# HGRN layer, pooling layer and two MLPs over prompt and sample tokens

A Trainium2 kernel in Tile, and a series of changes to it. Each change is traced through the code, then its result is given.

Every weight chunk is loaded by DMA, split into a high and a low F32R part, mostly in tag "s", and multiplied in three passes over eight 128-wide slices. `_Mix` interleaves generators with these products: a full product calls `tick()` four times, and each generator resumes after the number of ticks it yields, so the yields fix where its instructions stand in the code. For eight heads the HGRN part projects gate, query and value, builds decayed keys and queries at levels 1, 4 and 16, gathers scores in one tile `A`, and carries the state through `S`, while `samples` handles eight single-step tokens. Tile tracks data dependencies in code order and releases a slot when all accessors of its tile are done; `manual_schedule` additionally keeps the named engines in code order. The output projection, the first MLP, the windowed pooling layer and the second MLP follow, working on `x` in place.

## The inputs

The reference program's inputs, by name, type and shape:

~~~text
x_prompt: float32 [1, 512, 1024]
x_sample: float32 [8, 1, 1024]
state_hgrn: float32 [1, 8, 8, 128, 128]
state_pool: float32 [1, 8, 15, 1024]
hgrn_norm: float32 [1, 1024]
hgrn_w_in: float32 [1, 1024, 4096]
hgrn_lb: float32 [2, 1024]
hgrn_onorm: float32 [1, 1024]
hgrn_w_out: float32 [1, 1024, 1024]
pool_norm: float32 [1, 1024]
pool_w: float32 [1, 4, 256, 256]
pool_scale: float32 [1, 1024]
mlp_norm: float32 [2, 1024]
mlp_up: float32 [2, 1024, 4096]
mlp_down: float32 [2, 4096, 1024]
final_norm: float32 [1024]
~~~

## The kernel

This version passes the check below.

~~~python
from contextlib import ExitStack
import numpy as np
import concourse.bass as bass
import concourse.tile as tile
from concourse import mybir
F32 = mybir.dt.float32
F32R = mybir.dt.float32r
U8 = mybir.dt.uint8
AF = mybir.ActivationFunctionType
ALU = mybir.AluOpType
PSUM = bass.MemoryType.PSUM
P = 128
D = 1024
NT = D // P
L = 512
NB = 8
T = L + NB
HT = T // 2
H = 8
NJ = L // P
NS = NB + 1
FF = 4096
NF = FF // P
G = 8
GATED = 5
AGAIN = 3
SOON = 3
SUMS = 2
SLOTS = 24
EXTRA = 2
DEPTH = 2
FIRST_STEPS = (6, 2, 1, 1, 2, 3, 2, 2)
STEPS, NEXT_STEPS, LAST_STEPS = (6, 2, 2, 2, 2, 2, 3, 2), (5, 2, 1, 1, 2, 2, 3, 2), (3, 2, 2, 1, 1, 1, 2, 1)
SAMPLE, LAST_SAMPLE = (4, 4, 4, 1, 1), (5, 2, 3, 0, 1)
STATE = (7, 4)
EARLY = 2
WARM = 14
HIST = 15
EPS = 1e-6
QS = float(P) ** -0.5
WINS = (2, 4, 8, 16)
V_HN, V_LB0, V_LB1, V_ON, V_PN, V_PS, V_M0, V_M1, V_FN = (8 * i for i in range(9))
K_ID = 0
K_INV = K_ID + P
K_END = K_INV + 4 * 16
LEVELS = (1, 4, 16)
M_LEV = {b: 384 * i for i, b in enumerate(LEVELS)}
M_END = 384 * 3
def _constants():
    n = np.zeros((P, K_END), np.float32)
    n[:, K_ID:K_ID + P] = np.eye(P)
    for i, w in enumerate(WINS):
        n[:, K_INV + 16 * i:K_INV + 16 * i + 16] = 1.0 / np.minimum(w, np.arange(16) + 1)
    m = np.zeros((P, M_END), np.float32)
    s = np.arange(P)
    for b in LEVELS:
        blk = P // (4 * b)
        one = np.zeros((P, blk, 6, b), np.float32)
        for k in range(blk):
            for i, run in enumerate((0, 1, 2, 0, 1, 0)):
                one[(s // (4 * b) == k) & (s // b % 4 == run), k, i, :] = 1
        one = one.reshape(P, 192)
        m[:, M_LEV[b]:M_LEV[b] + 384] = np.concatenate([one, one], 1)
    return n, m
def _order():
    mlp0 = 4 * H + NT
    n = 2 * G * (NF // G)
    pool = mlp0 + n
    mlp1 = pool + 2
    down = pool - NT
    out = [(i, False) for i in range(down + 2)]
    out += [(pool + c, None) for c in range(2)]
    out += [(i, False) for i in range(down + 2, pool)]
    out += [(i, True) for i in range(down, down + AGAIN)]
    out += [(mlp1 + m, m > 2) for m in range(G)]
    out += [(mlp1 + G + m, True) for m in range(SOON)]
    out += [(mlp1 + m, m % 2 == 0) for m in range(G)]
    out += [(i, False) for i in range(mlp1 + G + SOON, mlp1 + n)]
    return out
class _Mix:
    def __init__(self):
        self.now = 0
        self.sides = []
        self.running = False
    def spawn(self, steps, delay=0):
        self.sides.append([self.now + delay, steps])
        if not self.running:
            self._run()
    def tick(self):
        self.now += 1
        self._run()
    def _run(self):
        self.running = True
        for side in list(self.sides):
            while side[0] <= self.now:
                try:
                    side[0] = self.now + next(side[1])
                except StopIteration:
                    self.sides.remove(side)
                    break
        self.running = False
    def drain(self):
        while self.sides:
            self.tick()
def _kernel(ctx, tc, wall, xT, vec, kst, msk, s0, hist, y_o, sp_o, ss_o, pp_o, ps_o):
    nc = tc.nc
    ctx.enter_context(tc.manual_schedule(engines={mybir.EngineType.PE}))
    cp = ctx.enter_context(tc.tile_pool(name="const", bufs=1))
    rp = ctx.enter_context(tc.tile_pool(name="raw", bufs=3))
    sp = ctx.enter_context(tc.tile_pool(name="slots", bufs=SLOTS))
    pa = ctx.enter_context(tc.tile_pool(name="pa", bufs=2, space=PSUM))
    pr = ctx.enter_context(tc.tile_pool(name="pr", bufs=4, space=PSUM))
    mix = _Mix()
    taken = [0]
    extra = []
    lent = []
    def slot(shape, name):
        if extra and name in ("wh", "wl"):
            lent.append(extra.pop()(shape, F32R, name="wx", bufs=EXTRA))
            return lent[-1]
        taken[0] += 1
        assert taken[0] <= SLOTS, (name, taken)
        return sp.tile(shape, F32R, name=name, tag="s", bufs=SLOTS)
    def give(n):
        taken[0] -= n
    def free(w):
        for t in w:
            i = next((i for i, e in enumerate(lent) if e is t), None)
            if i is None:
                give(1)
            else:
                lent.pop(i)
                extra.append(mp.tile)
    def pair(name):
        t = slot([P, 2, T], name)
        return t[:, 0, :], t[:, 1, :]
    order = _order()
    raw, ahead, halved = [], [], [0]
    depth = [DEPTH]
    def load():
        if order:
            i, engine = order.pop(0)
            w = rp.tile([P, NT, P], F32, name="w")
            nc.sync.dma_start(w, wall[i].rearrange("p (k m) -> p k m", m=P))
            raw.append((w, engine))
    pool_w = []
    def split():
        w, engine = raw.pop(0)
        if engine is None:
            wh, wl = (pp.tile([P, NT, P], F32R, name=n, bufs=2) for n in ("poolwh", "poolwl"))
        else:
            wh, wl = slot([P, NT, P], "wh"), slot([P, NT, P], "wl")
        ks = slice(0, NT // 2), slice(NT // 2, NT)
        def low(wait):
            for k in ks:
                yield wait
                (nc.gpsimd if engine else nc.vector).tensor_tensor(wl[:, k], w[:, k], wh[:, k], op=ALU.subtract)
            halved[0] -= 1
        halved[0] += 1
        for k in ks:
            nc.scalar.copy(wh[:, k], w[:, k])
        mix.spawn(low(1 if mix.now > 16 and not engine and mix.now < 230 else 0))
        (pool_w if engine is None else ahead).append((wh, wl))
    def top_up():
        while raw and len(ahead) < depth[0] and taken[0] + 2 <= SLOTS + len(extra):
            split()
        while order and len(raw) < 2 and len(raw) + halved[0] < 3:
            load()
    def weights():
        while not ahead:
            split()
        got = ahead.pop(0)
        top_up()
        return got
    def tick():
        top_up()
        mix.tick()
    vt = cp.tile([P, 72], F32, name="vt")
    kt = cp.tile([P, K_END], F32, name="kt")
    x = cp.tile([P, NT, T], F32, name="x")
    ident = kt[:, K_ID:K_ID + P]
    nc.sync.dma_start(vt, vec)
    load()
    for i in range(NT):
        nc.sync.dma_start(x[:, i, :], xT[:, i, :])
    load()
    mean_w = cp.tile([P, P], F32, name="mean_w")
    nc.vector.memset(mean_w, 1.0 / D)
    head_w = cp.tile([P, P], F32, name="head_w")
    nc.vector.memset(head_w, 1.0 / P)
    eps_t = cp.tile([P, 1], F32, name="eps_t")
    nc.vector.memset(eps_t, EPS)
    lb = cp.tile([P, 8], F32, name="lb")
    lb1 = cp.tile([P, 8], F32, name="lb1")
    nlb1 = cp.tile([P, 8], F32, name="nlb1")
    lmax = cp.tile([P, 8], F32, name="lmax")
    le = cp.tile([P, 2, 8], F32, name="le")
    lsum = cp.tile([P, 8], F32, name="lsum")
    nc.vector.tensor_tensor(lmax, vt[:, V_LB0:V_LB0 + 8], vt[:, V_LB1:V_LB1 + 8], op=ALU.max)
    for i in range(2):
        nc.vector.tensor_tensor(le[:, i, :], vt[:, V_LB0 + 8 * i:V_LB0 + 8 * i + 8], lmax, op=ALU.subtract)
    nc.scalar.activation(le, le, AF.Exp)
    nc.scalar.activation(lmax[:, 0:1], eps_t, AF.Sqrt)
    nc.vector.tensor_tensor(lsum, le[:, 0, :], le[:, 1, :], op=ALU.add)
    nc.vector.reciprocal(lsum, lsum)
    nc.vector.tensor_tensor(lb, le[:, 0, :], lsum, op=ALU.mult)
    nc.vector.tensor_scalar(lb1, lb, -1.0, 1.0, op0=ALU.mult, op1=ALU.add)
    nc.vector.tensor_scalar(nlb1, lb1, -1.0, None, op0=ALU.mult)
    split()
    def halves(t):
        return t.rearrange("p (h n) -> p h n", h=2)
    def span(h):
        return slice(0, T) if h is None else slice(h * HT, (h + 1) * HT)
    def wide(t, h):
        return halves(t) if h is None else t[:, span(h)]
    def mm3(out, lhs, rhs, first, last):
        for n, (a, b) in enumerate(((0, 0), (0, 1), (1, 0))):
            for o, r in zip(out, rhs):
                nc.tensor.matmul(o, lhs[a], r[b], start=first and n == 0, stop=last and n == 2)
    def product(w, u, h=None):
        if h is None:
            acc = pa.tile([P, 2, 512], F32, name="acc")
            out, hs, step = [acc[:, 0, :HT], acc[:, 1, :HT]], (0, 1), 2
        else:
            acc = pr.tile([P, 512], F32, name="pr")
            out, hs, step = [acc[:, :HT]], (h,), 4
        for k in range(NT):
            mm3(out, [p[:, k, :] for p in w], [[p[:, span(i)] for p in u[k]] for i in hs], k == 0, k == NT - 1)
            if (k + 1) % step == 0:
                tick()
        return acc[:, :, :HT] if h is None else acc[:, :HT]
    def use(u, h=None):
        w = weights()
        acc = product(w, u, h)
        free(w)
        return acc
    def split_norm(u, i, g, h=None):
        gc = vt[:, g + i:g + i + 1]
        s = span(h)
        nc.scalar.activation(u[0][:, s], x[:, i, s], AF.Identity, scale=gc)
        nc.vector.scalar_tensor_tensor(u[1][:, s], x[:, i, s], gc, u[0][:, s], op0=ALU.mult, op1=ALU.subtract)
    def squares(state, pool, i, h=None, add_engine=None, apart=False):
        s = span(h)
        if "sum" not in state:
            state["sum"] = pool.tile([P, T], F32, name="sqs", bufs=SUMS)
            state["begun"] = set()
        new = not state["begun"] & ({h, None} if h is not None else {0, 1, None})
        state["begun"].add(h)
        sq = state["sum"] if new else pool.tile([P, T], F32, name="sq", bufs=2)
        nc.scalar.activation(sq[:, s], x[:, i, s], AF.Square)
        if apart:
            state["last"] = sq
        elif not new:
            (add_engine or nc.vector).tensor_tensor(state["sum"][:, s], state["sum"][:, s], sq[:, s], op=ALU.add)
    def rstd(r, state, pool, hs=(0, 1)):
        for h in hs:
            s = span(h)
            ps = pr.tile([P, 512], F32, name="pr")
            last = state.pop("last", None)
            nc.tensor.matmul(ps[:, :HT], mean_w, state["sum"][:, s], start=True, stop=last is None)
            if last is not None:
                nc.tensor.matmul(ps[:, :HT], mean_w, last[:, s], start=False, stop=True)
            t = pool.tile([P, HT], F32, name="Y" if pool is hp else "rs", bufs=6 if pool is hp else 2)
            nc.scalar.activation(t, ps[:, :HT], AF.Sqrt, bias=eps_t)
            nc.vector.reciprocal(r[:, s], t)
        yield 0
    hctx = ExitStack()
    hp = hctx.enter_context(tc.tile_pool(name="h", bufs=1))
    warm = hp.tile([P, NJ, P], F32, name="oT")[:, 0, :]
    nc.gpsimd.memset(warm, 0.0)
    ps = pr.tile([P, 512], F32, name="pr")
    for i in range(WARM):
        nc.tensor.matmul(ps[:, :P], warm, warm, start=True, stop=True)
    held = ExitStack()
    held.enter_context(tc.manual_schedule(engines={mybir.EngineType.PE, mybir.EngineType.DVE, mybir.EngineType.Activation}))
    uin, parts = [], []
    if True:
        for i in range(NT):
            uin.append(pair("u"))
            split_norm(uin[i], i, V_HN)
        split()
        for i, (n, b) in enumerate((("og", 1), ("z", 3), ("z", 3), ("sg", 2), ("sg", 2), ("f", 1), ("k", 1), ("gs", 1))):
            t = hp.tile([P, T], F32, name=n, bufs=b)
            parts.append(t)
            if i % 4 == 3:
                nc.vector.tensor_tensor(t, x[:, i, :], x[:, i, :], op=ALU.mult)
            else:
                nc.scalar.activation(t, x[:, i, :], AF.Square)
            if i % 2:
                nc.vector.tensor_tensor(t, t, parts[i - 1], op=ALU.add)
    load()
    mt = hp.tile([P, M_END], U8, name="mt")
    nc.sync.dma_start(kt, kst)
    for c in range(0, M_END, 384):
        mf = hp.tile([P, 384], F32, name="W", bufs=2)
        nc.sync.dma_start(mf, msk[:, c:c + 384])
        nc.gpsimd.tensor_copy(mt[:, c:c + 384], mf)
    v8 = cp.tile([P, H, NB], F32, name="v8")
    osm, gs8, og8, sq8 = (hp.tile([P, H, NS], F32, name=n) for n in ("osm", "gs8", "og8", "sq8"))
    A = hp.tile([P, NJ, P], F32, name="A")
    nc.gpsimd.memset(A, 0.0)
    half_w = hp.tile([P, NJ], F32, name="half_w")
    nc.gpsimd.memset(half_w, -0.5)
    ones = hp.tile([P, 1], F32, name="ones")
    nc.gpsimd.memset(ones, 1.0)
    on = [None] * H
    normed, came, whole = [], [], set()
    r1 = hp.tile([P, T], F32, name="r1")
    first = []
    def project():
        acc = first.pop(0) if first else [use(uin)]
        z = hp.tile([P, T], F32, name="z", bufs=3)
        for h, a in zip((None,) if len(acc) == 1 else (0, 1), acc):
            nc.vector.tensor_tensor(wide(z, h), a, wide(r1, h), op=ALU.mult)
        return z
    def gate_key(h, c):
        fz = early_z.pop(0) if early_z else project()
        sg = hp.tile([P, T], F32, name="sg", bufs=2)
        nc.scalar.activation(sg, fz, AF.Sigmoid)
        f = hp.tile([P, T], F32, name="f")
        nc.vector.tensor_scalar(f, sg, lb1[:, h:h + 1], lb[:, h:h + 1], op0=ALU.mult, op1=ALU.add)
        k = hp.tile([P, T], F32, name="k")
        nc.scalar.activation(k, sg, AF.Identity, scale=nlb1[:, h:h + 1], bias=lb1[:, h:h + 1])
        c.update(f=f, k=k, Y=[k], R=[f])
    def decay_keys(c):
        for b in LEVELS:
            n = L // b
            R = c["R"][-1]
            R2 = hp.tile([P, n // 2], F32, name=f"R{2 * b}")
            R4 = hp.tile([P, n // 4], F32, name=f"R{4 * b}", bufs=2)
            Y2 = hp.tile([P, L], F32, name="Y", bufs=6)
            nc.vector.tensor_tensor(R2, R[:, 0:n:2], R[:, 1:n:2], op=ALU.mult)
            decay(Y2, c["Y"][-1], R, b, 0)
            decay(Y2, Y2, R2, 2 * b, 0)
            nc.vector.tensor_tensor(R4, R2[:, 0::2], R2[:, 1::2], op=ALU.mult)
            c["Y"].append(Y2)
            c["R"].append(R4)
            yield 1
        R = c["R"][-1]
        Y2 = hp.tile([P, L], F32, name="Y", bufs=6)
        decay(Y2, c["Y"][-1], R, 64, 0)
        c["Y"].append(Y2)
        c["R128"] = hp.tile([P, NJ], F32, name="R128", bufs=2)
        nc.vector.tensor_tensor(c["R128"], R[:, 0::2], R[:, 1::2], op=ALU.mult)
    def runs(t, b, s=2):
        return t[:, :L].rearrange("p (k s b) -> p k s b", s=s, b=b)
    def times(out, a, R):
        nc.vector.tensor_tensor(out, a, R.unsqueeze(len(out.shape) - 1).broadcast_to(out.shape), op=ALU.mult)
    def decay(out, X, R, b, side):
        a, o = runs(X, b), runs(out, b)
        times(o[:, :, side, :], a[:, :, side, :], R[:, 1 - side:L // b:2])
        if X is not out:
            nc.scalar.copy(o[:, :, 1 - side, :], a[:, :, 1 - side, :])
    def query(c):
        qz = early_z.pop(0) if early_z else project()
        qg = hp.tile([P, T], F32, name="sg", bufs=2)
        nc.scalar.activation(qg, qz, AF.Sigmoid)
        q = c["q"] = hp.tile([P, 1 + T], F32, name="q", bufs=2)
        nc.gpsimd.memset(q[:, 0:1], 0.0)
        nc.vector.scalar_tensor_tensor(q[:, 1:], qz, QS, qg, op0=ALU.mult, op1=ALU.mult)
        c["X"], c["W"] = [q], []
        moving(c, 0)
    def moving(c, lev):
        b = LEVELS[lev]
        n = L // b
        R = c["R"][lev][:, :n].rearrange("p (k s) -> p k s", s=4)
        X = runs(c["X"][-1], b, 4)
        W = hp.tile([P, n // 4, 6, b], F32, name="W", bufs=2)
        X4 = hp.tile([P, L], F32, name="X", bufs=4)
        Xo = runs(X4, b, 4)
        nc.scalar.copy(W[:, :, 0:3, :], X[:, :, 1:4, :])
        times(W[:, :, 4, :], X[:, :, 3, :], R[:, :, 2])
        times(W[:, :, 3::2, :], W[:, :, 1::3, :], R[:, :, 1:2].broadcast_to([P, n // 4, 2]))
        nc.scalar.copy(Xo[:, :, 0, :], X[:, :, 0, :])
        times(Xo[:, :, 1, :], X[:, :, 1, :], R[:, :, 0])
        times(Xo[:, :, 2:4, :], W[:, :, 3::2, :], R[:, :, 0:1].broadcast_to([P, n // 4, 2]))
        c["X"].append(X4)
        c["W"].append(W)
    def level(c, lev):
        b = LEVELS[lev]
        Y = c["Y"][lev]
        Wf = c["W"][lev].rearrange("p k s b -> p (k s b)")
        Av = A.rearrange("p j (k s b) -> p (j k) s b", s=4, b=b)
        kk = L // b // 8
        mv = mt[:, M_LEV[b]:M_LEV[b] + 384].rearrange("p (k s b) -> p k s b", s=6, b=b)
        for jj in range(2):
            ps = pr.tile([P, 512], F32, name="pr")
            for j in range(2):
                t0 = jj * 2 + j
                nc.tensor.matmul(ps[:, j * 192:(j + 1) * 192], Y[:, t0 * P:(t0 + 1) * P], Wf[:, t0 * 192:(t0 + 1) * 192], start=True, stop=True)
            pv = ps[:, :384].rearrange("p (k s b) -> p k s b", s=6, b=b)
            s = 0
            for d in range(1, 4):
                n = 4 - d
                nc.vector.copy_predicated(
                    Av[:, jj * kk:(jj + 1) * kk, d:4, :].rearrange("p k s b -> p k (s b)"),
                    mv[:, :, s:s + n, :].rearrange("p k s b -> p k (s b)"),
                    pv[:, :, s:s + n, :].rearrange("p k s b -> p k (s b)"))
                s += n
    outs, gates = {}, {}
    def recurrence(h, c):
        d = FIRST_STEPS if h == 0 else STEPS if h < H - 2 else NEXT_STEPS if h < H - 1 else LAST_STEPS
        yield 1
        moving(c, 1)
        yield d[0] - 1
        level(c, 0)
        moving(c, 2)
        X128 = hp.tile([P, L], F32, name="X", bufs=4)
        decay(X128, c["X"][-1], c["R"][-1], 64, 1)
        yield d[1]
        level(c, 1)
        yield d[2]
        level(c, 2)
        yield d[3]
        v = c["v"]
        vps = pr.tile([P, NJ, P], F32, name="pr")
        for j in range(NJ):
            nc.tensor.transpose(vps[:, j, :], v[:, j * P:(j + 1) * P], ident)
        vT = hp.tile([P, NJ, P], F32, name="vT")
        nc.scalar.copy(vT, vps)
        kps = pr.tile([P, NJ, P], F32, name="pr")
        for j in range(NJ):
            nc.tensor.transpose(kps[:, j, :], c["Y"][-1][:, j * P:(j + 1) * P], ident)
        kT = hp.tile([P, NJ, P], F32, name="kT")
        nc.scalar.copy(kT, kps)
        yield d[4]
        ups = pr.tile([P, NJ, P], F32, name="pr")
        for j in range(NJ):
            nc.tensor.matmul(ups[:, j, :], kT[:, j, :], vT[:, j, :], start=True, stop=True)
        S = hp.tile([P, NJ, P], F32, name="S")
        nc.scalar.copy(S[:, 0, :], ups[:, 0, :])
        for j in range(1, NJ):
            nc.vector.scalar_tensor_tensor(S[:, j, :], S[:, j - 1, :], c["R128"][:, j:j + 1], ups[:, j, :], op0=ALU.mult, op1=ALU.add)
        nc.sync.dma_start(sp_o[:, h, :], S[:, NJ - 1, :])
        ps = pr.tile([P, 512], F32, name="pr")
        X, Y = c["X"][3], c["Y"][3]
        for j in range(NJ):
            nc.tensor.matmul(ps[:64, j * 64:(j + 1) * 64], Y[:, j * P:j * P + 64], X[:, j * P + 64:(j + 1) * P], start=True, stop=True)
        nc.scalar.copy(A[:64, :, 64:], ps[:64, :256].rearrange("p (j t) -> p j t", t=64))
        yield d[5]
        ops = pr.tile([P, NJ, P], F32, name="pr")
        for j in range(NJ):
            nc.tensor.matmul(ops[:, j, :], A[:, j, :], vT[:, j, :], start=True, stop=j == 0)
            if j:
                nc.tensor.matmul(ops[:, j, :], X128[:, j * P:(j + 1) * P], S[:, j - 1, :], start=False, stop=True)
        late_ps = pr.tile([P, 512], F32, name="pr")
        nc.tensor.matmul(late_ps[:, 0:1], S[:, NJ - 1, :], c["q"][:, L:L + 1], start=True, stop=True)
        ss = hp.tile([P, NJ], F32, name="ss", bufs=2)
        oT = hp.tile([P, NJ, P], F32, name="oT")
        for j in range(NJ):
            nc.scalar.activation(oT[:, j, :], ops[:, j, :], AF.Square, accum_out=ss[:, j:j + 1])
        ms = hp.tile([P, NJ], F32, name="ms", bufs=2)
        nc.gpsimd.tensor_scalar(ms, ss, 1.0 / P, EPS, op0=ALU.mult, op1=ALU.add)
        rs = hp.tile([P, NJ], F32, name="rs4", bufs=2)
        nc.gpsimd.tensor_tensor(rs, ms, half_w, op=ALU.pow)
        yield d[6]
        nc.vector.tensor_copy(osm[:, h, 0:1], late_ps[:, 0:1])
        came.append(h)
        if len(came) == 2 * H:
            mix.spawn(late())
        for j in range(NJ):
            nc.scalar.activation(oT[:, j, :], ops[:, j, :], AF.Identity, scale=rs[:, j:j + 1])
        yield d[7]
        ps = pr.tile([P, NJ, P], F32, name="pr")
        for j in range(NJ):
            nc.tensor.transpose(ps[:, j, :], oT[:, j, :], ident)
        o = hp.tile([P, L], F32, name="o", bufs=2)
        nc.scalar.copy(o, ps.rearrange("p j t -> p (j t)"))
        outs[h] = o
        gated(h)
    def samples(h, c):
        NH = NB // 2
        d = LAST_SAMPLE if h == H - 1 else SAMPLE
        st = [hp.tile([P, NH, P + 1], F32, name="st", bufs=2) for _ in range(2)]
        for a in range(2):
            nc.sync.dma_start(st[a][:, :, :P], s0[:, h, a * NH:(a + 1) * NH])
        f, k, q = c["f"][:, L:], c["k"][:, L:], c["q"][:, L + 1:]
        fkq = hp.tile([P, 4, NB], F32, name="fkq")
        nc.gpsimd.tensor_tensor(fkq[:, 0, :], k, q, op=ALU.mult)
        nc.gpsimd.tensor_tensor(fkq[:, 1, :], f, q, op=ALU.mult)
        nc.gpsimd.tensor_copy(fkq[:, 2, :], f)
        nc.gpsimd.tensor_copy(fkq[:, 3, :], k)
        yield d[0]
        ps = pr.tile([P, 512], F32, name="pr")
        nc.tensor.transpose(ps[:3 * NB, :P], fkq[:, 1:4, :].rearrange("p n b -> p (n b)"), ident)
        nc.tensor.matmul(ps[:3 * NB, P:P + 1], fkq[:, 0:3, :].rearrange("p n b -> p (n b)"), ones, start=True, stop=True)
        rows = hp.tile([3 * NB, P + 1], F32, name="rows")
        nc.scalar.copy(rows, ps[:3 * NB, :P + 1])
        dr = tc.dram_tile([3 * NB, P + 1], F32, name=f"rows{h}")
        nc.sync.dma_start(dr, rows)
        drs.append(dr)
        tq = []
        for a in range(2):
            t = hp.tile([P, NH, P + 1], F32, name="bc", bufs=2)
            nc.sync.dma_start(t, dr[a * NH:(a + 1) * NH, :].unsqueeze(0).broadcast_to([P, NH, P + 1]))
            tq.append(t)
        yield d[1]
        for a in range(2):
            nc.gpsimd.tensor_copy(st[a][:, :, P:P + 1], c["v"][:, L + a * NH:L + (a + 1) * NH].unsqueeze(2))
        nc.gpsimd.tensor_copy(v8[:, h, :], c["v"][:, L:])
        yield d[2]
        for a in range(2):
            nc.vector.tensor_tensor(tq[a], tq[a], st[a], op=ALU.mult)
            yield d[3]
        yield d[4]
        for a in range(2):
            nc.vector.reduce_sum(osm[:, h, 1 + a * NH:1 + (a + 1) * NH], tq[a], axis=mybir.AxisListType.X)
        came.append(h)
        if len(came) == 2 * H:
            mix.spawn(late())
    drs = []
    def new_states():
        NH = NB // 2
        for h in range(H):
            for a in range(2):
                b = slice(a * NH, (a + 1) * NH)
                st = sn.tile([P, NH, P], F32, name="st", bufs=2)
                nc.sync.dma_start(st, s0[:, h, b])
                tf, tk = (sn.tile([P, NH, P], F32, name="bc", bufs=4) for _ in range(2))
                for n, t in ((1, tf), (2, tk)):
                    nc.sync.dma_start(t, drs[h][n * NB + a * NH:n * NB + (a + 1) * NH, :P].unsqueeze(0).broadcast_to([P, NH, P]))
                yield STATE[0]
                nc.gpsimd.tensor_tensor(st, st, tf, op=ALU.mult)
                nc.gpsimd.tensor_tensor(tk, tk, v8[:, h, b].unsqueeze(2).broadcast_to([P, NH, P]), op=ALU.mult)
                nc.gpsimd.tensor_tensor(st, st, tk, op=ALU.add)
                yield STATE[1]
                nc.sync.dma_start(ss_o[:, h, b], st)
        states.clear()
    def late():
        nc.vector.tensor_tensor(sq8, osm, osm, op=ALU.mult)
        yield 1
        n = H * NS
        ps = pr.tile([P, 512], F32, name="pr")
        nc.tensor.matmul(ps[:n, 0:1], sq8.rearrange("p h n -> p (h n)"), head_w[:, 0:1], start=True, stop=True)
        nr = hp.tile([n, 1], F32, name="nr")
        nc.vector.tensor_scalar(nr, ps[:n, 0:1], EPS, None, op0=ALU.add)
        nc.gpsimd.tensor_tensor(nr, nr, half_w[:n, 0:1], op=ALU.pow)
        yield 2
        nd = hp.tile([n, n], F32, name="nd")
        nc.vector.tensor_scalar(nd, ident[:n, :n], nr, float(P), op0=ALU.mult, op1=ALU.mult)
        nps = pr.tile([P, H, NS], F32, name="pr")
        nc.tensor.matmul(nps.rearrange("p h n -> p (h n)"), head_w[:n, :], nd, start=True, stop=True)
        nc.vector.tensor_tensor(og8, osm, nps, op=ALU.mult)
        normed.append(True)
        late_out(range(H))
    def late_out(hs):
        hs = [h for h in hs if normed and on[h] and h not in whole]
        whole.update(hs)
        for h in hs:
            nc.vector.tensor_tensor(og8[:, h, :], og8[:, h, :], gs8[:, h, :], op=ALU.mult)
        for h in hs:
            nc.scalar.copy(on[h][0][:, L - 1:], og8[:, h, :])
        for h in hs:
            nc.vector.tensor_tensor(on[h][1][:, L - 1:], og8[:, h, :], on[h][0][:, L - 1:], op=ALU.subtract)
    def gate(h):
        gz = project()
        gs = hp.tile([P, T], F32, name="gs")
        nc.scalar.activation(gs, gz, AF.Sigmoid)
        def rest():
            yield 1
            nc.vector.tensor_scalar(gs8[:, h, :], gs[:, L - 1:], vt[:, V_ON + h:V_ON + h + 1], None, op0=ALU.mult)
            gates[h] = gs
            gated(h)
        mix.spawn(rest())
    def gated(h):
        if h in gates and h in outs:
            mix.spawn(output(h))
    def output(h):
        og = hp.tile([P, T], F32, name="og")
        s = slice(0, L - 1)
        nc.vector.scalar_tensor_tensor(og[:, s], outs[h][:, 1:], vt[:, V_ON + h:V_ON + h + 1], gates[h][:, s], op0=ALU.mult, op1=ALU.mult)
        on[h] = pair("on")
        nc.scalar.copy(on[h][0][:, s], og[:, s])
        yield 1
        nc.vector.tensor_tensor(on[h][1][:, s], og[:, s], on[h][0][:, s], op=ALU.subtract)
        late_out([h])
    means = [pr.tile([P, 512], F32, name="pr") for _ in range(2)]
    def mean(i):
        for h in range(2):
            nc.tensor.matmul(means[h][:, :HT], mean_w, parts[i][:, span(h)], start=i == 1, stop=i == NT - 1)
    def means_in():
        for i in range(1, NT - 2, 2):
            mean(i)
            yield 1
        mean(NT - 1)
        for h in range(2):
            t = hp.tile([P, HT], F32, name="Y", bufs=6)
            nc.scalar.activation(t, means[h][:, :HT], AF.Sqrt, bias=eps_t)
            nc.vector.reciprocal(r1[:, span(h)], t)
    mix.spawn(means_in(), 5)
    first = [[use(uin)], [use(uin)]]
    w = weights()
    first.append([product(w, uin, h) for h in range(2)])
    free(w)
    early_z = [project() for _ in range(3)]
    for h in range(H):
        c = {}
        gate_key(h, c)
        if h:
            mix.spawn(decay_keys(c))
            query(c)
        else:
            query(c)
            mix.spawn(decay_keys(c))
        mix.spawn(recurrence(h, c))
        mix.spawn(samples(h, c), 1)
        c["v"] = early_z.pop(0) if early_z else project()
        if h < GATED:
            gate(h)
    for h in range(GATED, H):
        gate(h)
    mix.drain()
    held.close()
    give(NT)
    hctx.close()
    np_ = ctx.enter_context(tc.tile_pool(name="norm", bufs=1))
    def new_r():
        return np_.tile([P, T], F32, name="r2", bufs=2)
    u = []
    state = {}
    early = [weights() for _ in range(EARLY)]
    for h in range(2):
        for m, w in enumerate(early):
            nc.vector.tensor_tensor(x[:, m, span(h)], x[:, m, span(h)], product(w, on, h), op=ALU.add)
    for w in early:
        free(w)
    for m in range(NT):
        if m >= EARLY:
            acc = use(on)
            nc.vector.tensor_tensor(halves(x[:, m, :]), halves(x[:, m, :]), acc, op=ALU.add)
        u.append(pair("u"))
        split_norm(u[m], m, V_M0)
        squares(state, np_, m)
    give(H)
    r = new_r()
    mix.spawn(rstd(r, state, np_), 3)
    mp = ctx.enter_context(tc.tile_pool(name="m", bufs=2))
    extra += [mp.tile] * EXTRA
    sctx, steady = ExitStack(), ExitStack()
    sn = sctx.enter_context(tc.tile_pool(name="states", bufs=1))
    states = [True]
    mix.spawn(new_states(), 8)
    steady.enter_context(tc.manual_schedule(engines={mybir.EngineType.SP}))
    def mlp(u, r, after, full, apart=False, before_last=None):
        for g in range(NF // G):
            if g == NF // G - 1 and before_last:
                before_last()
            a = []
            def up_part(m, h):
                acc = use(u, h)
                def rest():
                    s = span(h)
                    if len(a) == m:
                        a.append(pair("a"))
                    t = mp.tile([P, T], F32, name="t")
                    nc.vector.scalar_tensor_tensor(wide(t, h), acc, 0.0, wide(r, h), op0=ALU.max, op1=ALU.mult)
                    nc.scalar.activation(t[:, s], t[:, s], AF.Square)
                    nc.scalar.copy(a[m][0][:, s], t[:, s])
                    nc.vector.tensor_tensor(a[m][1][:, s], t[:, s], a[m][0][:, s], op=ALU.subtract)
                return rest
            def down_part(m, w, h):
                acc = product(w, a, h)
                xs = wide(x[:, m, :], h)
                nc.vector.tensor_tensor(xs, xs, acc, op=ALU.add)
            soon = []
            if g == 0 and apart:
                for h in range(2):
                    rest = None
                    for m in range(G):
                        then = up_part(m, h)
                        if rest:
                            rest()
                        rest = then
                    rest()
                    for m in range(SOON if h == 0 else 0):
                        soon.append(weights())
                        down_part(m, soon[m], 0)
            else:
                for m in range(G):
                    up_part(m, None)()
            last = g == NF // G - 1
            if last:
                give(NT)
            for m in range(full if last else NT):
                w = soon[m] if m < len(soon) else weights()
                down_part(m, w, 1 if m < len(soon) else None)
                free(w)
                if last:
                    after(m, None)
            if last:
                kept = {}
                for m in range(full, NT):
                    w = weights()
                    down_part(m, w, 0)
                    if m < AGAIN:
                        free(w)
                    else:
                        kept[m] = w
                    after(m, 0)
                depth[0] = 1
                for m in [*range(AGAIN, NT), *range(full, AGAIN)]:
                    w = kept[m] if m in kept else weights()
                    down_part(m, w, 1)
                    free(w)
                    after(m, 1)
                    if m == NT - 1:
                        depth[0] = DEPTH
            give(G)
    E = HIST + HT
    ht = rp.tile([P, NT, HIST, NB], F32, name="w")
    nc.sync.dma_start(ht, hist)
    hsum = cp.tile([P, NT, NB], F32, name="hsum")
    pp = pe = ph = None
    def open_pool():
        nonlocal pp, pe, ph
        assert not states
        steady.close()
        sctx.close()
        pp = ctx.enter_context(tc.tile_pool(name="pool", bufs=1))
        pe = pp.tile([P, NT, HIST + T], F32, name="pe")
        nc.gpsimd.memset(pe[:, :, :HIST], 0.0)
        ph = pp.tile([P, NT, NB], F32, name="ph")
    for gi, w in enumerate(WINS):
        nc.vector.reduce_sum(hsum[:, 2 * gi:2 * gi + 2], ht[:, 2 * gi:2 * gi + 2, HIST - w + 1:, :].rearrange("p t j b -> p t b j"), axis=mybir.AxisListType.X)
    r_p = new_r()
    state_p, state_m, state_f = {}, {}, {}
    u1, zs = [], {}
    def unpooled(i, h):
        zh = pp.tile([P, HT + NB], F32R, name="zh", bufs=4)
        zl = pp.tile([P, HT + NB], F32R, name="zl", bufs=4)
        gc = vt[:, V_PN + i:V_PN + i + 1]
        nc.scalar.activation(zh[:, :HT], x[:, i, span(h)], AF.Identity, scale=gc)
        nc.vector.scalar_tensor_tensor(zl[:, :HT], x[:, i, span(h)], gc, zh[:, :HT], op0=ALU.mult, op1=ALU.subtract)
        if h == 1:
            nc.scalar.copy(zh[:, HT:], hsum[:, i, :])
            nc.vector.tensor_tensor(zl[:, HT:], hsum[:, i, :], zh[:, HT:], op=ALU.subtract)
        zs[i, h] = zh, zl
    def mapped(gi, h):
        n = HT + NB * h
        w = pool_w[gi // 2]
        acc = pa.tile([P, 2, 512], F32, name="acc")
        for m in range(2):
            for k in range(2):
                c = gi % 2 * 4 + m * 2 + k
                mm3([acc[:, m, :n]], [p[:, c, :] for p in w], [[p[:, :n] for p in zs[2 * gi + k, h]]], k == 0, k == 1)
        for m in range(2):
            i = 2 * gi + m
            sc = vt[:, V_PS + i:V_PS + i + 1]
            nc.scalar.activation(pe[:, i, HIST + h * HT:HIST + (h + 1) * HT], acc[:, m, :HT], AF.Identity, scale=sc)
            if h == 1:
                nc.scalar.activation(ph[:, i, :], acc[:, m, HT:n], AF.Identity, scale=sc)
        yield 0
    def windows(gi, h, n):
        w = WINS[gi]
        ii = slice(2 * gi, 2 * gi + 2)
        pg = pe[:, ii, h * HT:h * HT + E]
        xg = x[:, ii, span(h)]
        (nc.vector if h else nc.gpsimd).tensor_tensor(pg[:, :, HIST:], pg[:, :, HIST:], r_p[:, span(h)].unsqueeze(1).broadcast_to([P, 2, HT]), op=ALU.mult)
        nc.gpsimd.tensor_tensor(xg, xg, pg[:, :, HIST:], op=ALU.subtract)
        hi = E if h == 0 else HIST + L - HT
        s, d, b = pg, 1, HIST - (w - 1)
        while d < w:
            b += d
            s2 = pp.tile([P, 2, E], F32, name="s", bufs=3)
            nc.vector.tensor_tensor(s2[:, :, b:hi], s[:, :, b:hi], s[:, :, b - d:hi - d], op=ALU.add)
            s, d = s2, 2 * d
        c = w if h == 0 else 0
        nc.vector.scalar_tensor_tensor(xg[:, :, c:hi - HIST], s[:, :, HIST + c:hi], 1.0 / w, xg[:, :, c:hi - HIST], op0=ALU.mult, op1=ALU.add)
        t = pp.tile([P, 2, 16], F32, name="few", bufs=2)
        if h == 0:
            inv = kt[:, K_INV + 16 * gi:K_INV + 16 * gi + w].unsqueeze(1).broadcast_to([P, 2, w])
            nc.vector.tensor_tensor(t[:, :, :w], s[:, :, HIST:HIST + w], inv, op=ALU.mult)
            nc.vector.tensor_tensor(xg[:, :, :w], xg[:, :, :w], t[:, :, :w], op=ALU.add)
        else:
            nc.vector.tensor_tensor(t[:, :, :NB], pg[:, :, hi:], ph[:, ii, :], op=ALU.add)
            nc.vector.scalar_tensor_tensor(xg[:, :, L - HT:], t[:, :, :NB], 1.0 / w, xg[:, :, L - HT:], op0=ALU.mult, op1=ALU.add)
        for i in (2 * gi, 2 * gi + 1):
            if h == 0:
                u1.append(pair("u"))
            split_norm(u1[i], i, V_M1, h)
            squares(state_m, np_, i, h, add_engine=nc.gpsimd if h == 0 or n < 2 else nc.vector)
    def pool_states():
        n = HIST + NB
        tok = pp.tile([P, NT, n], F32, name="tok")
        nc.gpsimd.tensor_tensor(tok, x[:, :, L - HIST:], r_p[:, L - HIST:].unsqueeze(1).broadcast_to([P, NT, n]), op=ALU.mult)
        nc.gpsimd.tensor_tensor(tok, tok, vt[:, V_PN:V_PN + NT].unsqueeze(2).broadcast_to([P, NT, n]), op=ALU.mult)
        nc.sync.dma_start(pp_o, tok[:, :, :HIST])
        nc.sync.dma_start(ps_o[:, :, :HIST - 1, :], hist[:, :, 1:, :])
        nc.sync.dma_start(ps_o[:, :, HIST - 1, :], tok[:, :, HIST:])
    def pool_half(h):
        yield from rstd(r_p, state_p, np_, (h,))
        if h == 1:
            pool_states()
        for n, gi in enumerate((0, 1, 2, 3) if h == 0 else (2, 3, 0, 1)):
            yield 1 if n == 0 else 2
            windows(gi, h, n)
        if h == 0:
            r_m.append(new_r())
        mix.spawn(rstd(r_m[0], state_m, np_, (h,)), 8 if h == 0 else 14)
    done = [set(), set()]
    def after_mlp0(m, h):
        squares(state_p, np_, m, h, add_engine=nc.gpsimd)
        unpooled(m, h)
        done[h].add(m)
        if m ^ 1 in done[h]:
            mix.spawn(mapped(m // 2, h), 4)
        if len(done[h]) == NT:
            mix.spawn(pool_half(h), 3)
    r_m = []
    mlp(u, r, after_mlp0, 0, before_last=open_pool)
    r_f = new_r()
    def final(h):
        yield from rstd(r_f, state_f, np_, (h,))
        for i in range(NT):
            if h == 0:
                yield 1
            y = pe[:, i, h * HT:(h + 1) * HT]
            engine = nc.gpsimd if h == 1 and i % 3 == 2 else nc.vector
            engine.tensor_tensor(y, y, r_f[:, span(h)], op=ALU.mult)
            if i % 2:
                nc.sync.dma_start(y_o[:, i - 1:i + 1, span(h)], pe[:, i - 1:i + 1, h * HT:(h + 1) * HT])
    def after_mlp1(m, h):
        squares(state_f, np_, m, h, apart=h == 1 and m == NT - 1)
        s = span(h)
        nc.scalar.activation(pe[:, m, s], x[:, m, s], AF.Identity, scale=vt[:, V_FN + m:V_FN + m + 1])
        if m == NT - 1:
            mix.spawn(final(h), 3 if h == 0 else 0)
    mlp(u1, r_m[0], after_mlp1, AGAIN, True)
    mix.drain()
def _chunks(w_in, w_out, up, down, pool):
    out = []
    def cols(w, c):
        return w[:, c * P:(c + 1) * P].reshape(-1, P, P).transpose(1, 0, 2)
    for h in range(H):
        for part in (1, 0, 2):
            out.append(cols(w_in, part * H + h))
        if h < GATED:
            out.append(cols(w_in, 3 * H + h))
    for h in range(GATED, H):
        out.append(cols(w_in, 3 * H + h))
    for m in range(NT):
        out.append(cols(w_out, m))
    for layer in range(2):
        for g in range(NF // G):
            for m in range(G):
                out.append(cols(up[layer], g * G + m))
            for m in range(NT):
                out.append(cols(down[layer][g * G * P:(g + 1) * G * P], m))
        if layer == 0:
            t = pool.reshape(4, 2, P, 2, P).transpose(0, 3, 1, 2, 4).reshape(2, 8, P, P)
            out += [c.transpose(1, 0, 2) for c in t]
    return np.stack([c.reshape(P, D) for c in out])
def _columns(v):
    return np.asarray(v).reshape(-1, NT, P).transpose(2, 0, 1).reshape(P, -1)
def kernel(x_prompt, x_sample, state_hgrn, state_pool, hgrn_norm, hgrn_w_in, hgrn_lb, hgrn_onorm,
           hgrn_w_out, pool_norm, pool_w, pool_scale, mlp_norm, mlp_up, mlp_down, final_norm):
    import concourse.bacc as bacc
    from concourse.bass_utils import run_bass_kernel_spmd
    a = np.asarray
    x = np.concatenate([a(x_prompt)[0], a(x_sample)[:, 0]], 0)
    kst, msk = _constants()
    ins = {
        "wall": _chunks(a(hgrn_w_in)[0], a(hgrn_w_out)[0], a(mlp_up), a(mlp_down), a(pool_w)[0]),
        "xT": x.T.reshape(NT, P, T).transpose(1, 0, 2),
        "vec": np.concatenate([_columns(v) for v in (hgrn_norm, hgrn_lb, hgrn_onorm, pool_norm, pool_scale, mlp_norm, final_norm)], 1),
        "kst": kst,
        "msk": msk,
        "s0": a(state_hgrn)[0].transpose(3, 1, 0, 2),
        "hist": a(state_pool)[0].transpose(2, 1, 0).reshape(NT, P, HIST, NB).transpose(1, 0, 2, 3),
    }
    outs = {
        "y_o": (P, NT, T),
        "sp_o": (P, H, P),
        "ss_o": (P, H, NB, P),
        "pp_o": (P, NT, HIST),
        "ps_o": (P, NT, HIST, NB),
    }
    nc = bacc.Bacc("TRN2", target_bir_lowering=False, num_devices=1)
    ins = {n: np.ascontiguousarray(v) for n, v in ins.items()}
    args = [nc.dram_tensor(n, v.shape, mybir.dt.from_np(v.dtype), kind="ExternalInput").ap() for n, v in ins.items()]
    args += [nc.dram_tensor(n, s, F32, kind="ExternalOutput").ap() for n, s in outs.items()]
    with tile.TileContext(nc, schedule_with_timeline_sim=True) as tc:
        with ExitStack() as ctx:
            _kernel(ctx, tc, *args)
    got = run_bass_kernel_spmd(nc, [ins], core_ids=[0]).results[0]
    y = got["y_o"].transpose(1, 0, 2).reshape(D, T).T
    sp = got["sp_o"].transpose(1, 0, 2)[None, None]
    ss = got["ss_o"].transpose(2, 1, 3, 0)[None]
    pp = got["pp_o"].transpose(2, 1, 0).reshape(1, 1, HIST, D)
    ps = got["ps_o"].transpose(3, 2, 1, 0).reshape(1, NB, HIST, D)
    return tuple(np.ascontiguousarray(v) for v in (y[None, :L], y[L:, None], sp, ss, pp, ps))
~~~

## The check

Each version is built for the chip and then run in the instruction-level simulator with its race detector on. The run must end, and the outputs must be finite and agree with the reference within bounds. A version can fail by a data race (a PSUM bank conflict among them), a semaphore race, a deadlock, NaN or inf, wrong values, a read of memory that it has not written, or a refusal by the build. The simulator fills memory that was never written with NaN and refuses most reads of bytes that still belong to an earlier tile. Tile gives a tile its slot at its first write; tiles of one tag take their slots in the order in which the code first writes them, while other ready work may be reordered; a deadlock over slots is found when the kernel is built.

## Change 1, to the kernel above

~~~diff
--- before.py
+++ after.py
@@ -29,9 +29,9 @@
 SLOTS = 24
 EXTRA = 2
 DEPTH = 2
-FIRST_STEPS = (6, 2, 1, 1, 2, 3, 2, 2)
-STEPS, NEXT_STEPS, LAST_STEPS = (6, 2, 2, 2, 2, 2, 3, 2), (5, 2, 1, 1, 2, 2, 3, 2), (3, 2, 2, 1, 1, 1, 2, 1)
-SAMPLE, LAST_SAMPLE = (4, 4, 4, 1, 1), (5, 2, 3, 0, 1)
+FIRST_STEPS = (5, 2, 1, 1, 2, 3, 2, 2)
+STEPS, LAST_STEPS = (4, 2, 1, 1, 2, 2, 3, 2), (3, 2, 2, 1, 1, 1, 2, 1)
+SAMPLE, LAST_SAMPLE = (6, 3, 4, 1, 1), (5, 2, 3, 0, 1)
 STATE = (7, 4)
 EARLY = 2
 WARM = 14
@@ -260,7 +260,7 @@
             nc.tensor.matmul(ps[:, :HT], mean_w, state["sum"][:, s], start=True, stop=last is None)
             if last is not None:
                 nc.tensor.matmul(ps[:, :HT], mean_w, last[:, s], start=False, stop=True)
-            t = pool.tile([P, HT], F32, name="Y" if pool is hp else "rs", bufs=6 if pool is hp else 2)
+            t = pool.tile([P, HT], F32, name="Y" if pool is hp else "rs", bufs=5 if pool is hp else 2)
             nc.scalar.activation(t, ps[:, :HT], AF.Sqrt, bias=eps_t)
             nc.vector.reciprocal(r[:, s], t)
         yield 0
@@ -272,14 +272,14 @@
     for i in range(WARM):
         nc.tensor.matmul(ps[:, :P], warm, warm, start=True, stop=True)
     held = ExitStack()
-    held.enter_context(tc.manual_schedule(engines={mybir.EngineType.PE, mybir.EngineType.DVE, mybir.EngineType.Activation}))
+    held.enter_context(tc.manual_schedule(engines={mybir.EngineType.PE, mybir.EngineType.DVE}))
     uin, parts = [], []
-    if True:
+    with tc.manual_schedule(engines={mybir.EngineType.Activation}):
         for i in range(NT):
             uin.append(pair("u"))
             split_norm(uin[i], i, V_HN)
         split()
-        for i, (n, b) in enumerate((("og", 1), ("z", 3), ("z", 3), ("sg", 2), ("sg", 2), ("f", 1), ("k", 1), ("gs", 1))):
+        for i, (n, b) in enumerate((("og", 1), ("z", 2), ("z", 2), ("sg", 2), ("sg", 2), ("f", 1), ("k", 1), ("gs", 1))):
             t = hp.tile([P, T], F32, name=n, bufs=b)
             parts.append(t)
             if i % 4 == 3:
@@ -309,7 +309,7 @@
     first = []
     def project():
         acc = first.pop(0) if first else [use(uin)]
-        z = hp.tile([P, T], F32, name="z", bufs=3)
+        z = hp.tile([P, T], F32, name="z", bufs=2)
         for h, a in zip((None,) if len(acc) == 1 else (0, 1), acc):
             nc.vector.tensor_tensor(wide(z, h), a, wide(r1, h), op=ALU.mult)
         return z
@@ -320,7 +320,7 @@
         f = hp.tile([P, T], F32, name="f")
         nc.vector.tensor_scalar(f, sg, lb1[:, h:h + 1], lb[:, h:h + 1], op0=ALU.mult, op1=ALU.add)
         k = hp.tile([P, T], F32, name="k")
-        nc.scalar.activation(k, sg, AF.Identity, scale=nlb1[:, h:h + 1], bias=lb1[:, h:h + 1])
+        nc.vector.tensor_scalar(k, f, -1.0, 1.0, op0=ALU.mult, op1=ALU.add)
         c.update(f=f, k=k, Y=[k], R=[f])
     def decay_keys(c):
         for b in LEVELS:
@@ -328,7 +328,7 @@
             R = c["R"][-1]
             R2 = hp.tile([P, n // 2], F32, name=f"R{2 * b}")
             R4 = hp.tile([P, n // 4], F32, name=f"R{4 * b}", bufs=2)
-            Y2 = hp.tile([P, L], F32, name="Y", bufs=6)
+            Y2 = hp.tile([P, L], F32, name="Y", bufs=5)
             nc.vector.tensor_tensor(R2, R[:, 0:n:2], R[:, 1:n:2], op=ALU.mult)
             decay(Y2, c["Y"][-1], R, b, 0)
             decay(Y2, Y2, R2, 2 * b, 0)
@@ -337,7 +337,7 @@
             c["R"].append(R4)
             yield 1
         R = c["R"][-1]
-        Y2 = hp.tile([P, L], F32, name="Y", bufs=6)
+        Y2 = hp.tile([P, L], F32, name="Y", bufs=5)
         decay(Y2, c["Y"][-1], R, 64, 0)
         c["Y"].append(Y2)
         c["R128"] = hp.tile([P, NJ], F32, name="R128", bufs=2)
@@ -399,7 +399,7 @@
                 s += n
     outs, gates = {}, {}
     def recurrence(h, c):
-        d = FIRST_STEPS if h == 0 else STEPS if h < H - 2 else NEXT_STEPS if h < H - 1 else LAST_STEPS
+        d = FIRST_STEPS if h == 0 else STEPS if h < H - 1 else LAST_STEPS
         yield 1
         moving(c, 1)
         yield d[0] - 1
@@ -584,7 +584,7 @@
             yield 1
         mean(NT - 1)
         for h in range(2):
-            t = hp.tile([P, HT], F32, name="Y", bufs=6)
+            t = hp.tile([P, HT], F32, name="Y", bufs=5)
             nc.scalar.activation(t, means[h][:, :HT], AF.Sqrt, bias=eps_t)
             nc.vector.reciprocal(r1[:, span(h)], t)
     mix.spawn(means_in(), 5)
~~~

The change cuts "z" to two buffers and "Y" to five, leaves Activation held only around the `uin` block, computes `k` from `f` on the vector engine, and retimes `recurrence` and `samples`. Two things are to be checked: whether the third `project()` of `early_z` can obtain a "z" slot before held DVE work blocks, and whether each head's `Y` tiles are released before the next head's `decay_keys` needs their slots.

Before `early_z`, the "z" slots hold `parts[1]`, last read by `mean(1)` at tick 5, and `parts[2]`, last read by the add into `parts[3]`. Both reads are issued earlier, so two projections are written. The third multiply waits on DVE for the first tile, whose only reader is `nc.scalar.activation(sg, fz, AF.Sigmoid)`. That instruction is on Activation, not held there; it needs `fz` and an "sg" slot, which `mean(3)` and the add into `parts[5]` have released. Nothing behind the multiply is needed, so the slot returns. Later, a head's value tile is last read at most 10 ticks after the spawn, before the next value is projected, and each other "z" tile is fully read before the next projection is written, so two slots suffice.

Head 0's `recurrence` starts at tick 12 and last reads its "Y" tiles at 19, 20, 21 and 23. Head 1 writes its own at 20 to 23, so at most four of five are live. Heads 1 to 6 read at 6, 7, 8 and 10 ticks after their spawn, and the next `decay_keys` starts 8 or 12 after it: again at most four.

`A` is read 14 ticks after head 0's spawn and 12 after those of heads 1 to 6; the next head's `level(c, 0)` comes at 16, then 15 or more. `k` is one minus `f`.

Verdict: it passes the check.

Result: the version passed the check.

## Change 2, on top of change 1

~~~diff
--- before.py
+++ after.py
@@ -31,7 +31,7 @@
 DEPTH = 2
 FIRST_STEPS = (5, 2, 1, 1, 2, 3, 2, 2)
 STEPS, LAST_STEPS = (4, 2, 1, 1, 2, 2, 3, 2), (3, 2, 2, 1, 1, 1, 2, 1)
-SAMPLE, LAST_SAMPLE = (6, 3, 4, 1, 1), (5, 2, 3, 0, 1)
+SAMPLE, LAST_SAMPLE = (3, 4, 1, 1), (2, 3, 0, 1)
 STATE = (7, 4)
 EARLY = 2
 WARM = 14
@@ -318,9 +318,9 @@
         sg = hp.tile([P, T], F32, name="sg", bufs=2)
         nc.scalar.activation(sg, fz, AF.Sigmoid)
         f = hp.tile([P, T], F32, name="f")
-        nc.vector.tensor_scalar(f, sg, lb1[:, h:h + 1], lb[:, h:h + 1], op0=ALU.mult, op1=ALU.add)
+        nc.scalar.activation(f, sg, AF.Identity, scale=lb1[:, h:h + 1], bias=lb[:, h:h + 1])
         k = hp.tile([P, T], F32, name="k")
-        nc.vector.tensor_scalar(k, f, -1.0, 1.0, op0=ALU.mult, op1=ALU.add)
+        nc.scalar.activation(k, sg, AF.Identity, scale=nlb1[:, h:h + 1], bias=lb1[:, h:h + 1])
         c.update(f=f, k=k, Y=[k], R=[f])
     def decay_keys(c):
         for b in LEVELS:
@@ -470,7 +470,6 @@
         gated(h)
     def samples(h, c):
         NH = NB // 2
-        d = LAST_SAMPLE if h == H - 1 else SAMPLE
         st = [hp.tile([P, NH, P + 1], F32, name="st", bufs=2) for _ in range(2)]
         for a in range(2):
             nc.sync.dma_start(st[a][:, :, :P], s0[:, h, a * NH:(a + 1) * NH])
@@ -480,7 +479,7 @@
         nc.gpsimd.tensor_tensor(fkq[:, 1, :], f, q, op=ALU.mult)
         nc.gpsimd.tensor_copy(fkq[:, 2, :], f)
         nc.gpsimd.tensor_copy(fkq[:, 3, :], k)
-        yield d[0]
+        yield 2
         ps = pr.tile([P, 512], F32, name="pr")
         nc.tensor.transpose(ps[:3 * NB, :P], fkq[:, 1:4, :].rearrange("p n b -> p (n b)"), ident)
         nc.tensor.matmul(ps[:3 * NB, P:P + 1], fkq[:, 0:3, :].rearrange("p n b -> p (n b)"), ones, start=True, stop=True)
@@ -494,15 +493,16 @@
             t = hp.tile([P, NH, P + 1], F32, name="bc", bufs=2)
             nc.sync.dma_start(t, dr[a * NH:(a + 1) * NH, :].unsqueeze(0).broadcast_to([P, NH, P + 1]))
             tq.append(t)
-        yield d[1]
+        d = LAST_SAMPLE if h == H - 1 else SAMPLE
+        yield d[0]
         for a in range(2):
             nc.gpsimd.tensor_copy(st[a][:, :, P:P + 1], c["v"][:, L + a * NH:L + (a + 1) * NH].unsqueeze(2))
         nc.gpsimd.tensor_copy(v8[:, h, :], c["v"][:, L:])
-        yield d[2]
+        yield d[1]
         for a in range(2):
             nc.vector.tensor_tensor(tq[a], tq[a], st[a], op=ALU.mult)
-            yield d[3]
-        yield d[4]
+            yield d[2]
+        yield d[3]
         for a in range(2):
             nc.vector.reduce_sum(osm[:, h, 1 + a * NH:1 + (a + 1) * NH], tq[a], axis=mybir.AxisListType.X)
         came.append(h)
@@ -521,7 +521,8 @@
                     nc.sync.dma_start(t, drs[h][n * NB + a * NH:n * NB + (a + 1) * NH, :P].unsqueeze(0).broadcast_to([P, NH, P]))
                 yield STATE[0]
                 nc.gpsimd.tensor_tensor(st, st, tf, op=ALU.mult)
-                nc.gpsimd.tensor_tensor(tk, tk, v8[:, h, b].unsqueeze(2).broadcast_to([P, NH, P]), op=ALU.mult)
+                for i in range(NH):
+                    nc.scalar.activation(tk[:, i, :], tk[:, i, :], AF.Identity, scale=v8[:, h, a * NH + i:a * NH + i + 1])
                 nc.gpsimd.tensor_tensor(st, st, tk, op=ALU.add)
                 yield STATE[1]
                 nc.sync.dma_start(ss_o[:, h, b], st)
~~~

The change computes `f` and `k` by scalar activations, shortens the waits in `samples`, and replaces the `tk` product in `new_states` with one activation per sample. Two things are to be checked: whether `c["v"]` is assigned and the held engines' order is satisfiable when `samples` resumes after its shorter yields, and whether each `tk[:, i, :]` is scaled by the `v8` column of the same head and sample.

A product gives four ticks, so for heads 1 to 7 `c["v"]` is assigned right after the fourth tick behind the spawn of `recurrence`; head 0 takes it from `early_z` without a tick. `samples` starts at tick 1, resumes at 3 after `yield 2`, and reads `c["v"]` at 6, or at 5 for the last head. Both lie after the assignment.

The held PE transpose at 3 waits for `fkq`, written on gpsimd from tiles issued earlier. The held DVE products at 10 and 11 and the sums at 13 (at 8 and 9 for the last head) wait for DMA, gpsimd and Activation work issued earlier. Spawns are at least 12 ticks apart, so the next head loads "st" from 13 and "bc" from 15, after these reads. None of these held instructions waits on a later one.

`v8` lies in the const pool and receives `c["v"][:, L:]` for each head before `mix.drain()` ends. The slice `b` starts at `a * NH`, so `tk[:, i, :]` belongs to sample `a * NH + i`, the column used as `scale`. The Trainium skill's "ScalarE: Activation LUTs" gives a per-partition scale operand, so the product is the same.

Verdict: it passes the check.

Result: the version passed the check.

## Change 3, to the kernel above

~~~diff
--- before.py
+++ after.py
@@ -309,7 +309,7 @@
     first = []
     def project():
         acc = first.pop(0) if first else [use(uin)]
-        z = hp.tile([P, T], F32, name="z", bufs=3)
+        z = hp.tile([P, T], F32, name="z", bufs=2)
         for h, a in zip((None,) if len(acc) == 1 else (0, 1), acc):
             nc.vector.tensor_tensor(wide(z, h), a, wide(r1, h), op=ALU.mult)
         return z
@@ -320,7 +320,7 @@
         f = hp.tile([P, T], F32, name="f")
         nc.vector.tensor_scalar(f, sg, lb1[:, h:h + 1], lb[:, h:h + 1], op0=ALU.mult, op1=ALU.add)
         k = hp.tile([P, T], F32, name="k")
-        nc.scalar.activation(k, sg, AF.Identity, scale=nlb1[:, h:h + 1], bias=lb1[:, h:h + 1])
+        nc.vector.tensor_scalar(k, f, -1.0, 1.0, op0=ALU.mult, op1=ALU.add)
         c.update(f=f, k=k, Y=[k], R=[f])
     def decay_keys(c):
         for b in LEVELS:
@@ -328,7 +328,7 @@
             R = c["R"][-1]
             R2 = hp.tile([P, n // 2], F32, name=f"R{2 * b}")
             R4 = hp.tile([P, n // 4], F32, name=f"R{4 * b}", bufs=2)
-            Y2 = hp.tile([P, L], F32, name="Y", bufs=6)
+            Y2 = hp.tile([P, L], F32, name="Y", bufs=5)
             nc.vector.tensor_tensor(R2, R[:, 0:n:2], R[:, 1:n:2], op=ALU.mult)
             decay(Y2, c["Y"][-1], R, b, 0)
             decay(Y2, Y2, R2, 2 * b, 0)
~~~

The change gives `project`'s "z" two buffers and the looped `Y2` of `decay_keys` five, leaving other declarations of those tags unchanged, and computes `k` from `f` on the vector engine. Two things are to be checked: whether the third `early_z` tile can get a slot with PE, DVE and Activation held in code order, and whether "Y" slots free in time for the next head's `decay_keys`.

The block that fills `parts` lists `("z", 3)` twice, so pool `h` has declared tag "z" with three buffers before any projection. `project` now says `z = hp.tile([P, T], F32, name="z", bufs=2)`. Its first call comes from `early_z = [project() for _ in range(3)]`, and the products it consumes were already made into `first`. The tile's name is its tag, and one tag has one set of slots, so two contradicts three. The first of the three calls is refused while the kernel is traced; no third tile and no held order is ever reached.

Tag "Y" carries a second fault of the same kind. `means_in` declares it with `bufs=6` at tick 8, and the last `Y2` of `decay_keys` says six as well, while the loop asks for five. Head 0's `decay_keys` is spawned only after `early_z` is complete, at tick 12, so the "z" conflict is met first. The new `k`, one minus `f`, gives the same values and plays no part. The build ends inside `project`.

Verdict: the build refuses it.

Result: the version was refused by the build.

~~~text
AssertionError: In a pool, same tags must have the same bufs, align_bytes and offset, but bufs 2 != 3 or align_bytes 32 != 32 or offset None != None for z
  line 884, in kernel: _kernel(ctx, tc, *args)
  line 595, in _kernel: early_z = [project() for _ in range(3)]
  line 312, in project: z = hp.tile([P, T], F32, name="z", bufs=2)
~~~

## Change 4, to the kernel above

~~~diff
--- before.py
+++ after.py
@@ -272,9 +272,9 @@
     for i in range(WARM):
         nc.tensor.matmul(ps[:, :P], warm, warm, start=True, stop=True)
     held = ExitStack()
-    held.enter_context(tc.manual_schedule(engines={mybir.EngineType.PE, mybir.EngineType.DVE, mybir.EngineType.Activation}))
+    held.enter_context(tc.manual_schedule(engines={mybir.EngineType.PE, mybir.EngineType.DVE}))
     uin, parts = [], []
-    if True:
+    with tc.manual_schedule(engines={mybir.EngineType.Activation}):
         for i in range(NT):
             uin.append(pair("u"))
             split_norm(uin[i], i, V_HN)
~~~

The change removes Activation from the `held` manual schedule and holds it only around the block that fills `uin` and `parts`. Two things are to be checked: whether every "s" and "pr" slot that held PE and DVE work waits for can be released when later Activation work may be reordered, and whether PE and DVE keep an order inside the nested `manual_schedule` that meets the block's dependencies.

Tag "s" has 24 slots. `slot` counts `taken[0]` in code order under `assert taken[0] <= SLOTS`, and `free(w)` gives slots back only after every matmul of the product is issued. Tag "pr" has four: `means` hold two until tick 8, the halves of the third product hold two until `early_z`, and the later HGRN stages consume their tiles at once except `ops` and `late_ps`, which live across one yield, so three are live at most.

Tile writes the tiles of a tag first in code order. Take the oldest instruction not yet scheduled: every reader that must release its "s" or "pr" slot stands earlier and is done. Activation work that moves ahead can take no slot out of turn, so held PE and DVE work proceeds.

The nested block issues no matmul. Its DVE work is the `split_norm` subtractions, the `low` halves, and two squares and the sums in `parts`. It brings "s" to 12 of 24, and `parts` takes at most the declared count of each tag for the first time. Nothing there waits for a slot, and every input comes from an earlier line, so any order that respects the data is satisfiable.

Verdict: it passes the check.

Result: the version passed the check.

## Change 5, on top of change 2

~~~diff
--- before.py
+++ after.py
@@ -318,9 +318,9 @@
         sg = hp.tile([P, T], F32, name="sg", bufs=2)
         nc.scalar.activation(sg, fz, AF.Sigmoid)
         f = hp.tile([P, T], F32, name="f")
-        nc.scalar.activation(f, sg, AF.Identity, scale=lb1[:, h:h + 1], bias=lb[:, h:h + 1])
+        nc.vector.tensor_scalar(f, sg, lb1[:, h:h + 1], lb[:, h:h + 1], op0=ALU.mult, op1=ALU.add)
         k = hp.tile([P, T], F32, name="k")
-        nc.scalar.activation(k, sg, AF.Identity, scale=nlb1[:, h:h + 1], bias=lb1[:, h:h + 1])
+        nc.vector.tensor_scalar(k, f, -1.0, 1.0, op0=ALU.mult, op1=ALU.add)
         c.update(f=f, k=k, Y=[k], R=[f])
     def decay_keys(c):
         for b in LEVELS:
~~~

The change moves `f` and `k` in `gate_key` from scalar activations back to vector `tensor_scalar` operations, with `k` computed as one minus `f`. Two things are to be checked: whether the DVE writes of the single-buffered `f` and `k` can proceed in held order, given the earlier head's readers in `decay_keys` and `samples`, and whether the two-slot "z" tag lets the third `early_z` projection be written.

A head's `f` is read by the write of its `k`, by `moving(c, 0)` in `query`, by the first step of `decay_keys`, and by gpsimd in `samples` one tick after `recurrence` is spawned. Its `k` is read by that same step of `decay_keys`, by `samples`, and by the `level(c, 0)` matmuls, five ticks after the spawn for head 0 and four or three for the others. Spawns are 12 or 16 ticks apart, and the next `gate_key` stands four ticks before the next spawn, so 8 or 12 ticks after this one. Every reader is issued before the DVE write that needs its slot, and none depends on that write. `f` therefore waits only on work ahead of it, and `k` follows from `f` on the same engine.

The two "z" slots are free once `mean(1)` has read `parts[1]` and the add into `parts[3]` has read `parts[2]`. The first two `early_z` multiplies take them. The third waits for head 0's Sigmoid on `fz`, an Activation instruction that is not held, whose "sg" slot was released by `mean(3)` or by the add into `parts[5]`. `f` and `k` stand behind the multiply, and the Sigmoid needs neither.

Verdict: it passes the check.

Result: the version passed the check.

## Change 6, on top of change 4

~~~diff
--- before.py
+++ after.py
@@ -399,7 +399,7 @@
                 s += n
     outs, gates = {}, {}
     def recurrence(h, c):
-        d = FIRST_STEPS if h == 0 else STEPS if h < H - 2 else NEXT_STEPS if h < H - 1 else LAST_STEPS
+        d = FIRST_STEPS if h == 0 else STEPS if h < H - 1 else LAST_STEPS
         yield 1
         moving(c, 1)
         yield d[0] - 1
~~~

The change makes head `H - 2` in `recurrence` use `STEPS` in place of `NEXT_STEPS`, so its later stages are issued more ticks apart. Two things are to be checked: whether that head's `level` calls read their `Y` tiles before held work must wait for head `H - 1`'s `decay_keys` to take the slots, and whether its "X" and "W" tiles are released before head `H - 1`'s `query` needs them.

With four ticks per product, head 6's `recurrence` is spawned at tick 100 and head 7's at 112. `STEPS` puts head 6's `level` calls at 106, 108 and 110. Head 7's `decay_keys` writes "Y" at 108 to 111; with six slots, its third and fourth tiles follow the level 1 and level 2 reads. That place holds.

Head 7's `query` takes an "X" and a "W" at 112. Head 6's first two "X" tiles were last read by `moving` at 101 and 106, and its last two "W" tiles by `level` at 108 and 110. That place holds too.

What decides is `A`, a single tile for all heads. The first six entries of `STEPS` sum to 16, so head 6's `nc.tensor.matmul(ops[:, j, :], A[:, j, :], vT[:, j, :], start=True, stop=j == 0)` is issued at 116. Head 7's `level(c, 0)` writes `A` by `copy_predicated` at 115. Tile keeps this order, so no race arises, but head 6 reads head 7's scores inside each group of four tokens. Its prompt output is wrong, and the later layers carry the error on; `S` and `samples` never read `A`.

Verdict: it gives wrong values.

Result: the version gave wrong values.

~~~text
output 0 (1, 512, 1024): relative error 3.049e-02 (under 2e-2 is asked for); farthest at (0, 456, 997): 0.6193839907646179 for 1.0842183828353882
output 1 (8, 1, 1024): relative error 2.515e-06 (under 2e-2 is asked for); farthest at (2, 0, 98): 2.9424962997436523 for 2.942509174346924
output 2 (1, 1, 8, 128, 128): relative error 3.533e-06 (under 2e-2 is asked for); farthest at (0, 0, 7, 17, 38): -0.8680101037025452 for -0.8680192828178406
output 3 (1, 8, 8, 128, 128): relative error 1.154e-06 (under 2e-2 is asked for); farthest at (0, 2, 2, 83, 114): 0.11329197883605957 for 0.11328480392694473
output 4 (1, 1, 15, 1024): relative error 2.264e-02 (under 2e-2 is asked for); farthest at (0, 0, 9, 12): 0.4255768358707428 for 0.2820385992527008
[cut]
~~~

## Change 7, on top of change 1

~~~diff
--- before.py
+++ after.py
@@ -320,7 +320,7 @@
         f = hp.tile([P, T], F32, name="f")
         nc.vector.tensor_scalar(f, sg, lb1[:, h:h + 1], lb[:, h:h + 1], op0=ALU.mult, op1=ALU.add)
         k = hp.tile([P, T], F32, name="k")
-        nc.vector.tensor_scalar(k, f, -1.0, 1.0, op0=ALU.mult, op1=ALU.add)
+        nc.scalar.activation(k, sg, AF.Identity, scale=nlb1[:, h:h + 1], bias=lb1[:, h:h + 1])
         c.update(f=f, k=k, Y=[k], R=[f])
     def decay_keys(c):
         for b in LEVELS:
~~~

The change computes `k` in `gate_key` by a scalar activation on `sg` with `nlb1` and `lb1`, in place of a vector operation on `f`. Two things are to be checked: whether the unheld Activation write of `k` can get its single slot without waiting on DVE work ordered behind its own readers, and whether the two-slot "z" tag can serve the three `early_z` projections under the resulting order.

The readers of a head's `k` are the first step of `decay_keys`, the gpsimd work of `samples` one tick after `recurrence` is spawned, and the `level(c, 0)` matmuls, five ticks after the spawn for head 0 and four or three for the others. The next `gate_key` stands 8 or 12 ticks after that spawn, so all of them are issued before the activation that rewrites the slot. The DVE and PE readers keep code order, and the others need only earlier tiles, so none waits on the new `k`. Its inputs are `sg`, `lb1` and `nlb1`, the last two written before `held` begins. The value `lb1 - lb1 * sg` equals one minus `f`, because `lb1` is `1 - lb`.

`parts[1]` and `parts[2]`, the earlier "z" tiles, are last read by `mean(1)` and by the add into `parts[3]`, so two `early_z` multiplies find slots. The third waits on DVE for head 0's Sigmoid to read the first tile. `f` is queued behind that multiply, but the Sigmoid needs only `fz` and an "sg" slot already released, and Activation is not held. It runs, and the third tile gets its slot.

Verdict: it passes the check.

Result: the version passed the check.
